# A change to a kernel

A Trainium2 kernel in raw Bass. Each change is traced through the code before it is run; then its result is given, and at the end why.

## The inputs

From the reference program:

~~~python
D_MODEL = 1024
BATCH = 1
SEQ = 512
DEPTH = 1
HEAD_DIM = D_MODEL // 16
RET_HEADS = 8
NSA_HEADS = 8
NSA_KV_GROUPS = 2
HEADS_PER_GROUP = NSA_HEADS // NSA_KV_GROUPS
RET_WIDTH = RET_HEADS * HEAD_DIM
NSA_WIDTH = NSA_HEADS * HEAD_DIM
MIX_WIDTH = RET_WIDTH + NSA_WIDTH
KV_WIDTH = NSA_KV_GROUPS * HEAD_DIM
RET_CHUNK = 128
RET_ROPE_BASE = 10000.0
NSA_ROPE_BASE = 500000.0
ROPE_DIM = HEAD_DIM // 4
CMP_BLOCK = 32
CMP_STRIDE = 16
CMP_HIDDEN = 256
SLC_BLOCK = 64
SLC_TOPK = 16
WINDOW = 512
NSA_QBLK = 64
NEG = -1e30
BIG = 1e9
EPS = 1e-6
SPLITS = (RET_WIDTH, RET_WIDTH, RET_WIDTH, RET_WIDTH, NSA_WIDTH, 6 * KV_WIDTH, 3 * NSA_HEADS, NSA_WIDTH)
PROJ_WIDTH = sum(SPLITS)
CHUNK = 64
HEAD_DIM_2 = 64
H_SB = 8
H_CH = 8
W_SB = H_SB * HEAD_DIM_2
W_CH = H_CH * HEAD_DIM_2
MIX_WIDTH_2 = W_SB + W_CH
LOOKBACK = 8
BAND = (LOOKBACK + 1) * CHUNK
REL_CLIP = 128
Q_BLOCK = 128
D_FF = 2816
PLE_DIM = 256
NEG_INF = -1e30
_drawn_inputs = setup_inputs
def setup_inputs(seed=0):
    out = dict(first_inputs(seed))
    for name, value in second_inputs(seed + 1).items():
        if name != "x":
            out[name + "_2"] = value
    return out
def setup_inputs(seed=0):
    import zlib
    import numpy as np
    out = dict(_drawn_inputs(seed))
    spreads = {}
    factors = {'g_post': 2.729,
     'cmp_pe_k': 8.0,
     'cmp_w1_k': 2.773,
     'cmp_w2_k': 2.838,
     'cmp_pe_v': 4.865,
     'rel_bias_2': 8.0,
     'g_ffn2_pre_2': 2.855,
     'g_ffn2_post_2': 4.161}
    for name, (base, spread) in spreads.items():
        noise = np.random.default_rng([zlib.crc32(name.encode()), seed]).standard_normal(out[name].shape)
        drawn = base * np.exp(spread * noise) if base else spread * noise
        out[name] = __import__('jax').numpy.asarray(drawn.astype(out[name].dtype))
    for name, factor in factors.items():
        out[name] = (out[name] * factor).astype(out[name].dtype)
    return out
~~~

## The kernel

This version passes the check below. Parts that the changes do not touch are left out, as marked.

~~~python
from contextlib import ExitStack
import numpy as np
import concourse.bass as bass
from concourse import mybir
P = 128
SEQ = 512
DM = 1024
KT = DM // P
TT = SEQ // P
HD = 64
NH = 8
FF = 2816
# ... lines 13 to 16 left out
EPS = 1e-6
NEG = -1e30
SCALE = HD ** -0.5
PI = float(np.nextafter(np.float32(np.pi), np.float32(0)))
# ... lines 21 to 26 stand in the diff
I32 = mybir.dt.int32
ALU = mybir.AluOpType
ACT = mybir.ActivationFunctionType
# ... lines 30 to 44 stand in the diff
        base = (base + 63) // 64 * 64
        KB = 1024
        OFF_X = base
        OFF_U = OFF_X + 16 * KB
        OFF_RAW = OFF_U + 32 * KB
        OFF_WH = OFF_RAW + 16 * KB
        OFF_WL = OFF_WH + 8 * KB
        OFF_H = OFF_WL + 8 * KB
        OFF_T = OFF_H + 96 * KB
        OFF_S = OFF_T + 24 * KB
        def at(name, off, shape, dt=F32):
            return nc.alloc_sbuf_tensor_at(name, shape, dt, offset=off)
        X = at("X", OFF_X, [P, KT, SEQ])
        RG = at("RG", OFF_X, [P, 2, 4, SEQ])
        UH = at("UH", OFF_U, [P, KT, SEQ], F32R)
        UL = at("UL", OFF_U + 16 * KB, [P, KT, SEQ], F32R)
        W1 = at("W1", OFF_U, [P, 2, 16, HID])
        Y_U = at("Y_U", OFF_U, [P, KT, SEQ])
        RAW = at("RAW", OFF_RAW, [P, RAW_SLOTS, 1024])
        WH = at("WH", OFF_WH, [P, SPLIT_SLOTS, 1024], F32R)
        WL = at("WL", OFF_WL, [P, SPLIT_SLOTS, 1024], F32R)
        def hb(name, kb, shape, dt=F32):
# ... lines 67 to 72 stand in the diff
        DECAY = hb("DECAY", 48, [P, NH, SEQ])
        QNH, QNL = hb("QNH", 64, [P, 4, SEQ], F32R), hb("QNL", 72, [P, 4, SEQ], F32R)
        KNH, KNL = hb("KNH", 80, [P, 2, SEQ], F32R), hb("KNL", 84, [P, 2, SEQ], F32R)
        VNH, VNL = hb("VNH", 88, [P, 4, 256], F32R), hb("VNL", 92, [P, 4, 256], F32R)
        Y_H = hb("Y_H", 0, [P, KT, SEQ])
        ACC = hb("ACC", 0, [P, TT, SEQ])
        SCB = hb("SCB", 8, [P, TT, NH, 32])
        PTC = hb("PTC", 12, [P, TT, 2, P])
        W2K = hb("W2K", 16, [P, 2, 2, P])
        W2V = hb("W2V", 18, [P, 2, HD])
        HV4 = hb("HV4", 19, [P, 2, 2, 4, 32])
        BD = hb("BD", 21, [P, 2, 4, HD])
        KCF = hb("KCF", 23, [P, 4, 32])
        KCH, KCL = hb("KCH", 24, [P, 32], F32R), hb("KCL", 25, [P, 32], F32R)
        QAH, QAL = hb("QAH", 0, [P, 4, SEQ], F32R), hb("QAL", 8, [P, 4, SEQ], F32R)
        KAH, KAL = hb("KAH", 16, [P, 4, SEQ], F32R), hb("KAL", 24, [P, 4, SEQ], F32R)
        VAH, VAL = hb("VAH", 32, [P, 4, SEQ], F32R), hb("VAL", 40, [P, 4, SEQ], F32R)
        QBH, QBL = hb("QBH", 48, [P, 4, SEQ], F32R), hb("QBL", 56, [P, 4, SEQ], F32R)
        KBH, KBL = hb("KBH", 64, [P, 4, SEQ], F32R), hb("KBL", 72, [P, 4, SEQ], F32R)
        VBH, VBL = hb("VBH", 80, [P, 4, SEQ], F32R), hb("VBL", 88, [P, 4, SEQ], F32R)
        MBH, MBL = hb("MBH", 16, [P, 4, SEQ], F32R), hb("MBL", 24, [P, 4, SEQ], F32R)
        MAH = at("MAH", OFF_U, [P, 4, SEQ], F32R)
        MAL = at("MAL", OFF_U + 8 * KB, [P, 4, SEQ], F32R)
        BIAS = at("BIAS", OFF_U + 16 * KB, [P, NH, SEQ])
        SPH = at("SPH", OFF_U, [P, 2048], F32R)
        SPL = at("SPL", OFF_U + 8 * KB, [P, 2048], F32R)
        EP = hb("EP", 0, [P, KT, SEQ])
        YE = hb("YE", 32, [P, KT, SEQ])
        T = [at(f"T{n}", OFF_T + n * 2 * KB, [P, SEQ]) for n in range(12)]
        FC = [at(f"FC{n}", OFF_T + (4 + 2 * n) * 2 * KB, [P, 16, 2, NC]) for n in range(2)]
# ... lines 103 to 108 stand in the diff
        PTL = at("PTL", OFF_T + 8 * KB, [P, 2, SEQ], F32R)
        top = [OFF_S]
        def small(name, shape, dt=F32):
            n = int(np.prod(shape[1:])) * (2 if dt == BF16 else 4)
            t = at(name, top[0], shape, dt)
            top[0] += (n + 31) // 32 * 32
            return t
        CONST = small("CONST", [P, 3, P])
        IDENT, SWAP, ONES = CONST[:, 0, :], CONST[:, 1, :], CONST[:, 2, :]
        TRI = small("TRI", [P, 2, P], F32R)
        IDB = small("IDB", [P, P], BF16)
# ... lines 120 to 129 stand in the diff
        HIDT = small("HIDT", [P, 2, 2, 62])
        RT = small("RT", [P, TT])
        STAT = small("STAT", [P, 8, NH])
# ... lines 133 to 147 stand in the diff
        w_hi, w_lo, mm = sem("w_hi"), sem("w_lo"), sem("mm")
        class Chain:
            def __init__(self, eng, name):
                self.eng, self.sem, self.n = eng, sem(name), 0
            def done(self, ins):
                self.n += 1
                ins.then_inc(self.sem, 1)
                self.eng.wait_ge(self.sem, self.n)
        class Event:
            def __init__(self, name):
                self.sem, self.n = sem(name), 0
            def mark(self, ins):
                self.n += 1
                ins.then_inc(self.sem, 1)
                return ins
        def wait(eng, s, value):
            if value > 0:
                eng.wait_ge(s.sem if isinstance(s, Event) else s, value)
        uses, last = {}, {}
        def use(phase, index, bank, event, value):
            uses[phase, index] = (bank, last.get(bank))
            last[bank] = (event, value)
        def plan_banks():
# ... lines 171 to 180 left out
            for first, up, down, s, n0 in (("p2", "f1", "d1", 1, 0), ("p6", "f2", "d2", 5, FT)):
                if first == "p6":
                    for n in range(16):
                        use("p5", n, n % 4, E["p5_q"], n + 1)
                for m in range(8):
                    use(first, m, m % 4, E["x_sq"], 8 * s + m + 1)
# ... lines 187 to 189 left out
                for m in range(8):
                    use(down, m, m % 4, E["x_sq"], 8 * (s + 2) + m + 1)
# ... lines 192 to 194 left out
                use("pg", m, m % 4, E["pl_s"], m + 1)
        def mm3(out, lh, ll, rh, rl, start, stop):
            nc.tensor.matmul(out, lh, rh, start=start, stop=False)
# ... lines 198 to 204 stand in the diff
            "ada_gate gate_cols "
            "sb_z sb_m sb_l sb_sp sb_spm sb_sph sb_spl sb_zz sb_p sb_pm sb_hi sb_lo sb_pv "
            "p5_q p5_hi p5_lo p5_vhi p5_vlo rt_tr rt "
# ... lines 208 to 210 left out
        f_g, f_s, f_u, f_h, f_hh, f_hl = (sem(n) for n in "f_g f_s f_u f_h f_hh f_hl".split())
# ... lines 212 to 215 left out
        SBN.update(bank=lambda i: B[4 + i % 2], before=lambda i: i - 1, mh=MAH)
        BDN.update(bank=lambda i: B[3], before=lambda i: i, mh=MBH)
# ... lines 218 to 220 left out
        ROT_LO = ([QRL[:, j, :] for j in range(4)] + [KRL[:, j, :] for j in range(4)]
                  + [QNL[:, j, :] for j in range(4)] + [KNL[:, j, :] for j in range(2)])
        P5_KIND = ([None] * 8 + [TOK] * 4) * 2
        P5_HI = [W[:, j, :] for W in (QAH, KAH, QBH, KBH) for j in range(4)]
        P5_LO = [W[:, j, :] for W in (QAL, KAL, QBL, KBL) for j in range(4)]
        P5_SCALE = ([SCALE] * 4 + [1.0] * 4) * 2
        def sb_slot(h, kj):
            return 1536 if kj == 0 else (h % 2) * 768 + {3: 0, 2: P, 1: 3 * P}[kj]
        def nsa_unit(i, kind, h):
            g, j, L = h // 4, h % 4, (i + 1) * P
            rows, cols = slice(64 * g, 64 * g + 64), slice(i * P, (i + 1) * P)
            o = slice(kind * P + g * HD, kind * P + (g + 1) * HD)
            return {"L": L, "e": 2 * i + kind, "q": (QNH[rows, j, cols], QNL[rows, j, cols]),
                    "k": (KNH[rows, kind, 0:L], KNL[rows, kind, 0:L]), "mask": MASKB[:, 0, :], "bias": None,
                    "v": lambda b: (VNH[:, b, o], VNL[:, b, o])}
        def band_unit(i, h):
            L = (i + 1) * P
            rows, cols = slice(64 * (h % 2), 64 * (h % 2) + 64), slice(i * P, (i + 1) * P)
            o = slice(h * HD, (h + 1) * HD)
            return {"L": L, "e": i, "q": (QBH[rows, h // 2, cols], QBL[rows, h // 2, cols]),
                    "k": (KBH[rows, h // 2, 0:L], KBL[rows, h // 2, 0:L]), "mask": MASKB[:, 1, :],
# ... lines 242 to 244 left out
        BAND_UNITS = [band_unit(i, h) for i in range(TT) for h in range(NH)]
        block = ctx.enter_context(nc.Block())
        @block.sync
# ... lines 248 to 266 stand in the diff
                sp.dma_start(a["out"][k * P:(k + 1) * P], X[:, k, :]).then_inc(out_done, 16)
            sp.wait_ge(out_done, 16 * KT)
        @block.gpsimd
# ... lines 270 to 276 stand in the diff
            fetch(VEC2[:, :], a["vec2"], const_here)
# ... lines 278 to 283 stand in the diff
                fetch(W1[:, kv, :, :], a["w1"][kv], w1_here)
            wait(pool, E["ret_s"], 32)
            fetch(W2K[:, :, :, :], a["w2k"], w2_here)
            fetch(W2V[:, :, :], a["w2v"], w2_here)
            wait(pool, E["gn_m"], 4)
            wait(pool, at_m, 4)
            for k in range(2):
                fetch(X[:, 4 * k:4 * k + 4, :], a["x"][4 * k * P:(4 * k + 4) * P].rearrange("(k p) n -> p k n", p=P), x_again)
            def add_to_residual(b):
                for k in range(KT):
                    wait(pool, E["u_t"], 8 * b + k + 1)
                    x_new.mark(nc.gpsimd.tensor_tensor(X[:, k, :], X[:, k, :], T[10 + k % 2][:, :], ALU.add))
# ... lines 296 to 299 left out
            fetch(BIAS[:, :, :], a["bias"], bias_here)
            fetch(T[7][:, :], a["gout"][0:1].partition_broadcast(P), bias_here)
            wait(pool, E["p5_q"], 16)
            wait(pool, E["p5_vlo"], 8)
            fetch(T[6][:, :], a["gout"][1:2].partition_broadcast(P), bias_here)
            def drop_later(tile, done):
                done.mark(nc.gpsimd.affine_select(out=tile[:, 0:P], in_=tile[:, 0:P], pattern=[[1, P]],
# ... lines 307 to 317 left out
            fetch(PLT[:, :, :], a["p"].rearrange("(k p) n -> p k n", p=P), ple_here)
            add_to_residual(4)
            add_to_residual(5)
        @block.scalar
        def _(act):
# ... lines 323 to 330 stand in the diff
            def squares(src, s, k, first=8):
                wait(act, E["x_stats"], 8 * s + k - 1)
                return E["x_sq"].mark(f(T[first + k % 2][:, :], src, ACT.Square))
# ... lines 334 to 349 stand in the diff
                wait(act, E["u_t"], k + 1)
                E["u_hi"].mark(f(UH[:, k, :], T[10 + k % 2][:, :], ACT.Identity, bias=MOD[:, k:k + 1]))
            rot = 0
            for d in range(32):
# ... lines 354 to 357 left out
                bank = B[uses["p1", d][0]] if kind != TOK else None
                if kind == ROT:
                    E["q_copy"].mark(f(T[8 + P1_ROT[d] % 2][:, :], bank[:, :], ACT.Copy))
                elif kind == GATE:
                    E["gates"].mark(f(RG[:, d // 16, d % 4, :], bank[:, :], ACT.Silu))
# ... lines 363 to 380 left out
            E["cmp_silu"].mark(f(HIDT[:, :, :, :], B[7][:, 0:256].rearrange("p (a b n) -> p a b n", a=2, b=2)[:, :, :, 0:62], ACT.Silu))
# ... lines 382 to 393 left out
            def softmax_units(units, tag, evacuated, finish):
                N = len(units)
                for n in range(N + 6):
                    if n < N:
# ... lines 398 to 402 left out
                        tag["exp"].mark(f(T[n % 2][:, 0:L], B[4 + n % 2][:, 0:L], ACT.Exp,
                                          bias=NMAX[:, n % 4:n % 4 + 1], accum_out=SUMS[:, e % 3, h:h + 1]))
# ... lines 405 to 418 left out
            def project_out(phase, d0, s, Y):
                for m in range(8):
                    hi_of_weights(d0 + m + 2)
                    act.wait_ge(mm, d0 + m + 1)
                    bank = B[uses[phase, m][0]]
                    f(Y[:, m, :], bank[:, :], ACT.Copy)
                    squares(bank[:, :], s, m)
                rms(s, B[4], T[7])
            def prepare(b, s, scale):
                for k in range(KT):
                    wait(act, x_new, 8 * (b - 1) + k + 1)
                    kw = {} if scale is None else {"scale": scale[:, k:k + 1]}
                    E["u_hi"].mark(f(UH[:, k, :], X[:, k, :], ACT.Copy, **kw))
                    if s is not None:
                        squares(X[:, k, :], s, k)
# ... lines 434 to 440 stand in the diff
                        act.wait_ge(raw_here[nxt], i * 16 + 16 * (c4 + 1 + (j >= 2)))
                        act.wait_ge(mm, i * 4 + (d0 + j + 1))
                        f(WH[:, j % 2, :], RAW[:, nxt, :], ACT.Copy).then_inc(w_hi, 1)
                        if j % 2 == 0:
                            act.wait_ge(f_g, i * 2 + (n0 + j // 2 + 1))
                            f(T[2 + j // 2][:, :], T[j // 2][:, :], ACT.Silu).then_inc(f_s, 1)
# ... lines 447 to 449 left out
            def mlp_down(phase, d0, s):
                for c in range(24):
                    hi_of_weights(d0 + c + 2)
                    if c % 3 == 2:
                        act.wait_ge(mm, d0 + c + 1)
                        m = c // 3
                        bank = B[uses[phase, m][0]]
                        f(Y_U[:, m, :], bank[:, :], ACT.Copy)
                        squares(bank[:, :], s, m)
                rms(s, B[4], T[7])
            project_out("p2", D_P2, 1, Y_H)
            prepare(1, 2, VECS[:, V_F1PRE:V_F1PRE + 8])
            mlp_up(D_F1, 0)
            mlp_down("d1", D_D1, 3)
            prepare(2, 4, VECS[:, V_MPRE:V_MPRE + 8])
            n = 0
            for c in range(24):
# ... lines 467 to 473 left out
                        for t in range(TT):
                            E["p5_vhi"].mark(f(VH[:, t, :], B[4 + t][:, :], ACT.Copy, scale=RT[:, t:t + 1]))
                else:
# ... lines 477 to 482 stand in the diff
                    h, kj = u // 4, 3 - u % 4
                    L, o = SEQ - P * kj, sb_slot(h, kj)
                    wait(act, E["sb_spm"], u + 1)
                    wait(act, E["sb_zz"], 4 * h if kj == 0 else 4 * (h - 1))
                    E["sb_sph"].mark(f(SPH[:, o:o + L], T[2 + u % 2][:, 0:L], ACT.Copy))
                if n < 32:
                    L = P * (n % 4 + 1)
                    wait(act, E["sb_m"], n + 1)
                    chain.done(f(T[n % 2][:, 0:L], T[n % 2][:, 0:L], ACT.Exp))
# ... lines 492 to 504 left out
            def head_norm(tag, src, i, MH):
                f(T[5][:, :], src, ACT.Square, accum_out=STAT[:, 0, i:i + 1]).then_inc(tag["sq"].sem, 1)
                act.wait_ge(tag["sq"].sem, i + 1)
                tag["std"].mark(f(STAT[:, 1, i:i + 1], STAT[:, 0, i:i + 1], ACT.Sqrt, scale=1.0 / SEQ, bias=EPS))
                wait(act, tag["tr"], i + 1)
                tag["hi"].mark(f(MH[:, :, i * P:(i + 1) * P], tag["bank"](i)[:, :].rearrange("p (k q) -> p k q", k=4), ACT.Copy))
# ... lines 511 to 531 left out
            for m in range(9):
# ... lines 533 to 539 left out
                if m >= 1:
                    wait(act, pl_y, m)
                    squares(YE[:, m - 1, :], 8, m - 1)
            rms(8, B[4], T[7])
        @block.vector
        def _(dve):
            chain = Chain(dve, "dve_chain")
            v = nc.vector
            tt, ts, stt = v.tensor_tensor, v.tensor_scalar, v.scalar_tensor_tensor
            def lo_of_weights(d):
                dve.wait_ge(w_hi, d + 1)
                tt(WL[:, d % 2, :], RAW[:, d % 4, :], WH[:, d % 2, :], ALU.subtract).then_inc(w_lo, 1)
            def rstd(s, tile):
# ... lines 553 to 559 stand in the diff
            dve.wait_ge(pos_here, 16)
            chain.done(v.tensor_copy(T[10][:, :], POSI[:, :]))
            for n in range(2):
                r, q = T[8 + n][:, :], T[7][:, :]
                chain.done(ts(r, T[10][:, :], COLS[:, n:n + 1], None, ALU.mult))
                chain.done(ts(q, r, 1.0 / TWO_PI, ROUND, ALU.mult, ALU.add))
                chain.done(ts(q, q, ROUND, None, ALU.subtract))
                for part in TWO_PI_PARTS:
                    chain.done(stt(r, q, -part, r, ALU.mult, ALU.add))
                E["angle"].mark(ts(r, r, PI, -PI, ALU.min, ALU.max))
            for n in range(2):
                wait(dve, E["sines"], 2 * n + 2)
# ... lines 572 to 580 stand in the diff
                    wait(dve, E["u_lo"], k - 1)
                    E["u_t"].mark(stt(T[10 + k % 2][:, :], X[:, k, :], GS[:, k:k + 1], T[6][:, :], ALU.mult, ALU.mult))
                if k >= 1:
                    wait(dve, E["u_hi"], k)
                    E["u_lo"].mark(stt(UL[:, k - 1, :], T[10 + (k - 1) % 2][:, :], MOD[:, k - 1:k], UH[:, k - 1, :],
                                       ALU.add, ALU.subtract))
            lo_of_weights(0)
            lo_of_weights(1)
            for d in range(32):
# ... lines 590 to 595 stand in the diff
                    bank = B[uses["p1", d][0]]
                    for g in range(2):
                        rows = slice(64 * g, 64 * g + 64)
                        tok = bank[rows, :].rearrange("p (n r) -> p r n", r=16)
                        for l2 in range(2):
                            for part in range(2):
                                pe = PE2[rows, kv, 16 * part + l2:16 * part + 16:2]
                                ins = tt(FC[kv][64 * l2:64 * l2 + 64, 8 * part:8 * part + 8, g, :],
                                         tok[:, l2:16:2, part:part + NC],
                                         pe.unsqueeze(2).broadcast_to([64, 8, NC]), ALU.add)
# ... lines 606 to 613 left out
                if d and P1_KIND[d - 1] == ROT:
# ... lines 615 to 618 left out
                    tt(T[10][:, :], T[8 + r % 2][:, :], C[:, :], ALU.mult)
                    chain.done(tt(T[11][:, :], B[3][:, :], S[:, :], ALU.mult))
                    E["q_rot"].mark(tt(T[10][:, :], T[10][:, :], T[11][:, :], ALU.add))
                    wait(dve, E["q_hi"], r + 1)
                    E["q_lo"].mark(stt(ROT_LO[r], T[10][:, :], ROT_HI[r][1], ROT_HI[r][0], ALU.mult, ALU.subtract))
            dve.wait_ge(decay_here, 16)
            for n in range(33):
                if n < 32:
# ... lines 627 to 629 left out
                    E["ret_p"].mark(tt(T[n % 2][:, 0:L], B[4 + n % 3][:, 0:L], DECAY[:, h, 0:L], ALU.mult))
# ... lines 631 to 636 left out
            v.memset(KCF[:, :, :], 0.0)
            v.memset(BD[:, :, :, :], 0.0)
            chain.done(v.memset(HV4[:, :, :, :, :], 0.0))
# ... lines 640 to 648 stand in the diff
                tt(KCF[rows, 1, 0:NC], B[6][rows, g * NC:(g + 1) * NC], T[2][rows, NC:SEQ:16], ALU.mult)
                chain.done(tt(KCF[rows, 2, 0:NC], B[6][rows, 64 + g * NC:64 + (g + 1) * NC], T[3][rows, NC:SEQ:16], ALU.mult))
                chain.done(tt(KCF[rows, 0, 0:NC], KCF[rows, 1, 0:NC], KCF[rows, 2, 0:NC], ALU.add))
            chain.done(v.tensor_copy(KCH[:, :], KCF[:, 0, :]))
            E["cmp_kl"].mark(tt(KCL[:, :], KCF[:, 0, :], KCH[:, :], ALU.subtract))
            for g in range(2):
                for j in range(4):
                    rows = slice(32 * j, 32 * j + 32)
                    E["cmp_bd"].mark(v.tensor_copy(BD[rows, g, j, :], B[6][rows, P + HD * g:P + HD * (g + 1)]))
            wait(dve, E["ret_pv"], 32)
            for i in range(TT):
# ... lines 660 to 662 left out
                chain.done(v.tensor_reduce(STAT[:, 0, :], o3, AX.X, ALU.add))
                chain.done(ts(STAT[:, 1, :], STAT[:, 0, :], -1.0 / HD, None, ALU.mult))
                wait(dve, E["gn_tr"], i - 1)
                E["gn_x"].mark(tt(x3, o3, STAT[:, 1, :].unsqueeze(2).broadcast_to([P, NH, HD]), ALU.add))
                wait(dve, E["gn_sq"], i + 1)
                E["gn_var"].mark(v.tensor_reduce(STAT[:, 2, :], T[2 + i % 2][:, :].rearrange("p (h e) -> p h e", h=NH), AX.X, ALU.add))
                wait(dve, E["gn_std"], i + 1)
                chain.done(v.reciprocal(STAT[:, 4, :], STAT[:, 3, :]))
                E["gn_y"].mark(tt(x3, x3, STAT[:, 4, :].unsqueeze(2).broadcast_to([P, NH, HD]), ALU.mult))
                wait(dve, E["gn_tr"], i + 1)
                wait(dve, E["gn_lo"], i)
                E["gn_m"].mark(tt(TM[:, :, :], B[7][:, :].rearrange("p (k q) -> p k q", k=4), RG[:, 0, :, cols], ALU.mult))
# ... lines 675 to 677 left out
            def over_heads(which, heads):
                return CMASK[:, which, :, :].unsqueeze(2).broadcast_to([P, TT, heads, 32])
# ... lines 680 to 736 left out
            def prepare(b, Y, gain, s_y, s_x, scale):
                rstd(s_y, T[7])
                for k in range(KT + 1):
# ... lines 740 to 742 left out
                    if k >= 1 and b < 5:
                        wait(dve, E["u_hi"], 8 * b + k)
# ... lines 745 to 751 left out
            def mlp_up(d0, n0):
                with dve.Fori(0, 11) as i:
                    for j in range(4):
                        nxt = (j + 2) % 4
                        dve.wait_ge(w_hi, i * 4 + (d0 + j + 3))
                        tt(WL[:, j % 2, :], RAW[:, nxt, :], WH[:, j % 2, :], ALU.subtract).then_inc(w_lo, 1)
                        at_n = n0 + j // 2 + 1
                        if j % 2 == 0:
                            tt(T[j // 2][:, :], B[j][:, :], T[6][:, :], ALU.mult).then_inc(f_g, 1)
                        else:
                            tt(T[4][:, :], B[j][:, :], T[6][:, :], ALU.mult).then_inc(f_u, 1)
                            dve.wait_ge(f_u, i * 2 + at_n)
                            dve.wait_ge(f_s, i * 2 + at_n)
                            tt(T[5][:, :], T[4][:, :], T[2 + j // 2][:, :], ALU.mult).then_inc(f_h, 1)
# ... lines 766 to 770 left out
            wait(dve, E["gate_cols"], 1)
# ... lines 772 to 822 left out
            def head_norm(tag, src, gain, i, ML):
# ... lines 824 to 829 left out
                bank = tag["bank"](i)[:, :].rearrange("p (k q) -> p k q", k=4)
                MH = tag["mh"]
                tag["lo"].mark(tt(ML[:, :, cols], bank, MH[:, :, cols], ALU.subtract))
# ... lines 833 to 835 left out
            def band_evacuate(e):
                o, w = by_head(B[e % 2][:, :], STAT[:, 2, :])
                band_ev.mark(tt(T[2 + e % 2][:, :].rearrange("p (h e) -> p h e", h=NH), o, w, ALU.mult))
# ... lines 839 to 846 left out
            prepare(3, Y_H, VECS[:, V_MPOST:V_MPOST + 8], 5, 6, VEC2[:, V2_F2PRE:V2_F2PRE + 8])
            mlp_up(D_F2, 22)
            chain.done(ts(SC[:, :], VEC2[:, V2_F2POST:V2_F2POST + 8], 0.5, None, ALU.mult))
# ... lines 850 to 853 left out
            prepare(4, Y_U, SC, 7, None, None)
            for c in range(2):
                lo_of_weights(D_PL + c + 2)
            for m in range(8):
                if m + 2 < 8:
                    lo_of_weights(D_PL + 2 + m + 2)
                wait(dve, E["pl_s"], m + 1)
                pl_y.mark(tt(YE[:, m, :], EP[:, m, :], T[m % 2][:, :], ALU.mult))
            prepare(5, YE, VEC2[:, V2_PLE:V2_PLE + 8], 8, None, None)
        @block.tensor
        def _(pe):
            mat = nc.tensor.matmul
            def stats(s, k, bank, first=8):
                wait(pe, E["x_sq"], 8 * s + k + 1)
                E["x_stats"].mark(mat(bank[:, :], ONES, T[first + k % 2][:, :], start=(k == 0), stop=(k == KT - 1)))
            def wtile(W, d, n, width=P):
                return W[:, d % 2, n * width:(n + 1) * width]
            def bank_of(phase, n):
                bank, freed = uses[phase, n]
# ... lines 873 to 886 stand in the diff
                    if each is not None:
                        each(k)
                    ins = mm3(out[:, :], wtile(WH, d, k), wtile(WL, d, k), uh(k), ul(k), k == 0, k == KT - 1)
# ... lines 890 to 892 left out
                if each is not None:
                    each(KT, True)
            def token_chunk(d, q, N):
                pe.wait_ge(w_lo, d + 1)
                for kk in range(2):
                    k = 2 * q + kk
                    for t in range(TT):
                        cols = slice(t * P, (t + 1) * P)
                        ins = mm3(B[4 + t][:, 0:N], UH[:, k, cols], UL[:, k, cols], wtile(WH, d, kk, N), wtile(WL, d, kk, N),
# ... lines 902 to 912 stand in the diff
                    if d % 4 == 0:
                        wait(pe, E["v_lo"], 4 if d > 16 else 0)
                    token_chunk(d, d % 4, 512 if d < 16 else 280)
                else:
                    out = bank_of("p1", d)
                    feature_chunk(d, out, *u_in, each=(lambda k, after=False: None if after else wait(pe, E["u_lo"], k + 1)) if d == 0 else None)
                if d and P1_KIND[d - 1] == ROT:
# ... lines 920 to 922 left out
                    E["q_swap"].mark(mat(B[3][:, :], SWAP, T[8 + r % 2][:, :], start=True, stop=True))
# ... lines 924 to 928 left out
            for n in range(32 + 2):
                if n < 32:
                    h, kj = n // 4, n % 4
                    rows, cols = slice(64 * (h % 2), 64 * (h % 2) + 64), slice(kj * P, (kj + 1) * P)
                    L = SEQ - P * kj
                    wait(pe, E["ret_p"], n - 2)
                    E["ret_s"].mark(mm3(B[4 + n % 3][:, 0:L], KRH[rows, h // 2, cols], KRL[rows, h // 2, cols],
                                        QRH[rows, h // 2, kj * P:], QRL[rows, h // 2, kj * P:], True, True))
# ... lines 937 to 948 left out
            for kv in range(2):
                for hf in range(2):
                    for lp in range(16):
                        ins = mat(B[7][:, (2 * kv + hf) * 64:(2 * kv + hf) * 64 + 62], W1[:, kv, lp, hf * P:(hf + 1) * P],
# ... lines 953 to 959 stand in the diff
                for hf in range(2):
                    mat(B[6][:, 64 * swapped:64 * swapped + 62], W2K[:, hf, swapped, :], HIDT[:, 0, hf, :],
                        start=(hf == 0), stop=(hf == 1))
            wait(pe, E["cmp_dup"], 2)
            for g in range(2):
                for hf in range(2):
                    ins = mat(B[6][:, P + HD * g:P + HD * (g + 1)], HV4[:, hf, g, :, :], W2V[:, hf, :],
                              start=(hf == 0), stop=(hf == 1))
            E["cmp_kv"].mark(ins)
            def transposes(bank, tile):
                for k in range(4):
                    ins = nc.tensor.transpose(bank[:, k * P:(k + 1) * P], tile[:, k * P:(k + 1) * P], IDENT)
                return ins
            for i in range(TT):
# ... lines 974 to 980 stand in the diff
                    g, j = h // 4, h % 4
                    rows, cols = slice(64 * g, 64 * g + 64), slice(i * P, (i + 1) * P)
                    o = i * P + 32 * j
                    ins = mm3(B[4 + g][:, o:o + 32], QNH[rows, j, cols], QNL[rows, j, cols], KCH[rows, :], KCL[rows, :],
# ... lines 985 to 989 left out
            for i in range(TT):
# ... lines 991 to 997 left out
                for g in range(2):
                    ins = mat(B[(7, 3)[i % 2]][:, g * 256:(g + 1) * 256], PTC[:, i, g, :], BD[:, g, :, :], start=True, stop=True)
                E["cmp_o"].mark(ins)
            wait(pe, E["cmp_acc"], TT)
            def softmax_units(units, tag, evacuated, ring, finish):
                N = len(units)
                for n in range(N + 6):
                    if n < N:
# ... lines 1006 to 1010 left out
                        if x["bias"] is not None:
                            mat(S[:, 0:L], IDENT, x["bias"], start=False, stop=False)
# ... lines 1013 to 1050 left out
            def first_of(b, s):
                def each(k, after=False):
                    if not after:
                        wait(pe, E["u_lo"], 8 * b + k + 1)
# ... lines 1055 to 1057 left out
            def mlp_up(phase, d0, n0, b, s):
# ... lines 1059 to 1061 left out
                with pe.Fori(1, 11) as i:
                    for j in range(4):
                        pe.wait_ge(w_lo, i * 4 + (d0 + j + 1))
# ... lines 1065 to 1068 left out
            def mlp_down(phase, d0, s, hidden):
                for m in range(8):
                    out = bank_of(phase, m)
                    for part in range(3):
                        d = d0 + 3 * m + part
                        pe.wait_ge(w_lo, d + 1)
# ... lines 1075 to 1088 left out
            for c in range(24):
# ... lines 1090 to 1100 left out
                if c == 0:
                    wait(pe, E["x_rstd"], 5)
# ... lines 1103 to 1106 left out
            for n in range(32 + 4):
                if n < 32:
                    h, kj = n // 4, 3 - n % 4
                    rows, cols = slice(64 * (h % 2), 64 * (h % 2) + 64), slice(kj * P, (kj + 1) * P)
# ... lines 1111 to 1152 left out
            for c in range(2):
                pe.wait_ge(w_lo, D_PL + c + 1)
# ... lines 1155 to 1160 left out
            for m in range(8):
                out = bank_of("pg", m)
                feature_chunk(D_PL + 2 + m, out, *u_in,
                              each=(lambda k, after=False: None if after else wait(pe, E["u_lo"], 32 + k + 1)) if m == 0 else None)
# ... lines 1165 to 1190 left out
def feature_tiles(w):
    K, M = w.shape
    return w.reshape(K // P, P, M // P, P).transpose(2, 1, 0, 3).reshape(M // P, P, K)
# ... lines 1194 to 1197 left out
def down_tiles(w):
    t = feature_tiles(w)
# ... lines 1200 to 1203 left out
def layout(inp):
    w_in, w_in2 = inp["w_in"][0], inp["w_in_2"][0]
    pair = np.r_[0:8, 16:40, 8:16, 40:64]
    heads = lambda first, order, perm: np.concatenate([first + HD * h + perm for h in order])
    plain = np.arange(HD)
    nq = heads(2048, [0, 4, 1, 5, 2, 6, 3, 7], pair)
# ... lines 1210 to 1228 stand in the diff
        ffn(inp["w_ffn2_gate_2"][0], inp["w_ffn2_up_2"][0]), down_tiles(inp["w_ffn2_down_2"][0]),
        pp, feature_tiles(inp["w_ple_gate_2"][0])])
    vec = lambda *names: np.concatenate([vector_tiles(inp[n][0]) for n in names], 1)
    w2k = inp["cmp_w2_k"][0]
    doubled = lambda perm: w2k[:, np.r_[perm, perm]].reshape(2, P, P).transpose(1, 0, 2)
    pe2 = np.stack([np.tile(inp[n][0].T, (2, 1)) for n in ("cmp_pe_k", "cmp_pe_v")], 1)
# ... lines 1235 to 1243 stand in the diff
        "w1": np.stack([inp[n][0].reshape(16, P, HID).transpose(1, 0, 2) for n in ("cmp_w1_k", "cmp_w1_v")]),
        "w2k": np.stack([doubled(pair), doubled(np.r_[pair[32:], pair[:32]])], 2),
        "w2v": inp["cmp_w2_v"][0].reshape(2, P, HD).transpose(1, 0, 2),
        "bias": inp["rel_bias_2"][0][:, dist].transpose(1, 0, 2),
        "p": inp["p_2"][0, 0].T,
    }
def kernel(**inputs):
# ... lines 1251 to 1257 stand in the diff
         for k, v in arrays.items()}
    a["out"] = nc.dram_tensor("out", (DM, SEQ), F32, kind="ExternalOutput").ap()
    build(nc, a)
    r = run(nc, [{"in_" + k: v for k, v in arrays.items()}], core_ids=[0])
    return np.ascontiguousarray(r.results[0]["out"].T)[None]
~~~

## The check

Each version is built for the chip and then run in the instruction-level simulator with its race detector on. The run must end, and the outputs must be finite and agree with the reference within bounds. A version can fail by a data race, a semaphore race, a deadlock, NaN or inf, wrong values, a read of memory that it has not written, or a refusal by the build. The simulator fills memory that was never written with NaN and refuses most reads of bytes that still belong to an earlier tile. The race detector takes semaphore waits and drains, with what follows from them, as order. Queue order serves between TensorE's matmuls and transposes, except in the row-tile case below; on another engine it does not order a compute instruction's write after an earlier compute instruction's read, whatever the distance. It also counts as data races, when nothing orders them, two engines on one PSUM bank and 32-partition quadrant, reads included; two matmuls from different row tiles of one tiling mode into one bank and quadrant; and two Pool instructions in which different Q7 cores both read or both write the same 16 partitions, the cores being counted from each operand's start partition. A wait on an engine's compute instruction covers its earlier compute instructions. Most reads of SBUF or PSUM bytes last written under another tensor's name are refused, padding included.

## Change 1, to the kernel above

~~~diff
--- before.py
+++ after.py
@@ -21,6 +21,7 @@
 TWO_PI = 2 * np.pi
 ROUND = 1.5 * 2.0 ** 23
 TWO_PI_PARTS = (6.28125, 0.0019350051879882812, TWO_PI - 6.28125 - 0.0019350051879882812)
+EXP_LN_SET, SILU_SET = 6, 18
 F32 = mybir.dt.float32
 F32R = mybir.dt.float32r
 BF16 = mybir.dt.bfloat16
@@ -30,15 +31,12 @@
 AX = mybir.AxisListType
 D_P1, D_P2, D_F1, D_D1, D_P5, D_P6, D_F2, D_D2, D_PL = 0, 32, 40, 84, 108, 132, 140, 184, 208
 N_DENSE = 218
-ADA1, ADA2 = 16, 8
-N_CHUNK = N_DENSE + ADA1 + ADA2
-ADA_GATE_C = ADA1 + 32
+ADA = 24
+ADA_GROUP = 4
 RAW_SLOTS = 4
 SPLIT_SLOTS = 2
 ROT, TOK, GATE, CMP = "rot", "tok", "gate", "cmp"
 P1_KIND = [ROT] * 8 + [TOK] * 4 + [GATE] * 4 + [ROT] * 4 + [CMP] * 2 + [ROT] * 2 + [TOK] * 4 + [GATE] * 4
-def stream_index(d):
-    return d + ADA1 + (ADA2 if d >= 32 else 0)
 def build(nc, a):
     with ExitStack() as ctx:
         base = nc.sbuf_base
@@ -67,6 +65,7 @@
             return at(name, OFF_H + kb * KB, shape, dt)
         HH = hb("HH", 0, [P, FT, SEQ], F32R)
         HL = hb("HL", 44, [P, FT, SEQ], F32R)
+        WADA = hb("WADA", 0, [P, ADA, DM])
         QRH, QRL = hb("QRH", 0, [P, 4, SEQ], F32R), hb("QRL", 8, [P, 4, SEQ], F32R)
         KRH, KRL = hb("KRH", 16, [P, 4, SEQ], F32R), hb("KRL", 24, [P, 4, SEQ], F32R)
         VRH, VRL = hb("VRH", 32, [P, 4, SEQ], F32R), hb("VRL", 40, [P, 4, SEQ], F32R)
@@ -103,6 +102,7 @@
         AH = [at(f"AH{n}", OFF_T + (8 + n) * 2 * KB, [P, SEQ], F32R) for n in range(2)]
         AL = [at(f"AL{n}", OFF_T + (10 + n) * 2 * KB, [P, SEQ], F32R) for n in range(2)]
         POSI = at("POSI", OFF_T + 11 * 2 * KB, [P, SEQ], I32)
+        CROW = at("CROW", OFF_T + 4 * 2 * KB, [P, DM])
         TM = at("TM", OFF_T + 4 * 2 * KB, [P, 4, P])
         PLT = at("PLT", OFF_T, [P, 2, SEQ])
         PTH = at("PTH", OFF_T + 4 * KB, [P, 2, SEQ], F32R)
@@ -120,10 +120,11 @@
         MASKB = small("MASKB", [P, 2, P], BF16)
         CMASK = small("CMASK", [P, 2, TT, 32])
         COLS = small("COLS", [P, 4])
-        VECS = small("VECS", [P, 80])
+        VECS = small("VECS", [P, 72])
         MOD = small("MOD", [P, 24])
         GS = small("GS", [P, 8])
         SC = small("SC", [P, 8])
+        DOTS = small("DOTS", [P, ADA])
         GC = small("GC", [P, 8])
         GLS = small("GLS", [P, TT, 24])
         PE2 = small("PE2", [P, 2, 32])
@@ -133,15 +134,16 @@
         NMAX = small("NMAX", [P, 4])
         SUMS = small("SUMS", [P, 3, NH])
         assert top[0] <= nc.sbuf_usable_end, (top[0], nc.sbuf_usable_end)
-        V_C, V_BADA, V_GPRE, V_GPOST = 0, 8, 32, 40
-        V_F1PRE, V_F1POST, V_MPRE, V_MPOST = 48, 56, 64, 72
+        V_BADA, V_GPRE, V_GPOST = 0, 24, 32
+        V_F1PRE, V_F1POST, V_MPRE, V_MPOST = 40, 48, 56, 64
         VEC2 = small("VEC2", [P, 24])
         V2_F2PRE, V2_F2POST, V2_PLE = 0, 8, 16
         B = [nc.alloc_psum_tensor(f"B{n}", [P, SEQ], F32) for n in range(8)]
         def sem(name):
             return ctx.enter_context(nc.semaphore(name))
         raw_here = [sem(f"raw_here{n}") for n in range(RAW_SLOTS)]
-        ada_used = sem("ada_used")
+        ada_here = [sem(f"ada_here{n}") for n in range(ADA // ADA_GROUP)]
+        c_here, vecs_here = sem("c_here"), sem("vecs_here")
         const_here, x_here, pos_here = sem("const_here"), sem("x_here"), sem("pos_here")
         x_again, w1_here, decay_here, w2_here = sem("x_again"), sem("w1_here"), sem("decay_here"), sem("w2_here")
         bias_here, ple_here, out_done = sem("bias_here"), sem("ple_here"), sem("out_done")
@@ -198,7 +200,7 @@
             nc.tensor.matmul(out, lh, rl, start=False, stop=False)
             return nc.tensor.matmul(out, ll, rh, start=False, stop=stop)
         E = {n: Event(n) for n in (
-            "silu_c x_sq angle sines tables_ready x_stats x_rms x_rstd u_t u_hi u_lo "
+            "silu_c ada_dot x_sq angle sines tables_ready x_stats x_rms x_rstd u_t u_hi u_lo "
             "q_copy q_swap q_rot q_hi q_lo v_hi v_lo k_flat gates "
             "ret_s ret_p ret_hi ret_lo ret_pv gn_x gn_sq gn_var gn_std gn_y gn_tr gn_m gn_hi gn_lo "
             "cmp_h cmp_silu cmp_dup cmp_kv cmp_kf cmp_kh cmp_kl cmp_bd cmp_s cmp_sub cmp_exp cmp_p cmp_t cmp_tc cmp_o cmp_acc "
@@ -248,19 +250,27 @@
         def _(sp):
             def load(c, slot):
                 sp.dma_start(RAW[:, slot, :], a["stream"][c]).then_inc(raw_here[slot], 16)
+            def load_ada(n):
+                rows = a["w_ada"][n * ADA_GROUP * P:(n + 1) * ADA_GROUP * P]
+                sp.dma_start(WADA[:, n * ADA_GROUP:(n + 1) * ADA_GROUP, :],
+                             rows.rearrange("(m p) k -> p m k", p=P)).then_inc(ada_here[n], 16)
+            sp.dma_start(CROW[:, :], a["c"].partition_broadcast(P)).then_inc(c_here, 16)
+            sp.dma_start(VECS[:, :], a["vecs"]).then_inc(vecs_here, 16)
             for k in range(2):
                 sp.dma_start(X[:, 4 * k:4 * k + 4, :],
                              a["x"][4 * k * P:(4 * k + 4) * P].rearrange("(k p) n -> p k n", p=P)).then_inc(x_here, 16)
+            for n in range(4):
+                load_ada(n)
             for c in range(RAW_SLOTS):
                 load(c, c)
-            for first, end, freed, lag in ((1, 5, ada_used, 3), (5, 13, w_lo, 19), (13, 15, ada_used, 35),
-                                           (15, N_CHUNK // 4, w_lo, 27)):
-                with sp.Fori(first, end) as i:
-                    for j in range(RAW_SLOTS):
-                        sp.wait_ge(freed, 4 * i + j - lag)
-                        load(4 * i + j, j)
-            for c in range(N_CHUNK // 4 * 4, N_CHUNK):
-                sp.wait_ge(w_lo, c - 27)
+            for n in range(4, 6):
+                load_ada(n)
+            with sp.Fori(1, N_DENSE // 4) as i:
+                for j in range(RAW_SLOTS):
+                    sp.wait_ge(w_lo, 4 * i + (j - 3))
+                    load(4 * i + j, j)
+            for c in range(N_DENSE // 4 * 4, N_DENSE):
+                sp.wait_ge(w_lo, c - 3)
                 load(c, c % 4)
             for k in range(KT):
                 wait(sp, x_new, 32 + k + 1)
@@ -270,7 +280,6 @@
         def _(pool):
             def fetch(dst, src, s):
                 pool.dma_start(dst, src).then_inc(s, 16)
-            fetch(VECS[:, :], a["vecs"], const_here)
             fetch(CONST[:, :, :], a["const"], const_here)
             fetch(COLS[:, :], a["cols"], const_here)
             fetch(POSI[:, :], a["positions"].partition_broadcast(P), pos_here)
@@ -278,6 +287,7 @@
             fetch(PE2[:, :, :], a["pe2"], const_here)
             fetch(CMASK[:, :, :, :], a["cmask"], const_here)
             fetch(T[0][:, 0:4 * P], a["tri_mask"], const_here)
+            wait(pool, E["ada_dot"], 16)
             fetch(DECAY[:, :, :], a["decay"], decay_here)
             pool.wait_ge(mm, D_P2)
             for kv in range(2):
@@ -323,8 +333,12 @@
             chain = Chain(act, "act_chain")
             def f(out, in_, func, **kw):
                 return nc.scalar.activation(out, in_, func, **kw)
+            def table_set(which):
+                nc.scalar.add_instruction(mybir.InstLoadActFuncSet(
+                    name=nc.get_next_instruction_name(), engine=mybir.EngineType.Activation, ins=[], outs=[],
+                    act_func_set_id=which))
             def hi_of_weights(d):
-                act.wait_ge(raw_here[d % 4], 16 * (stream_index(d) // 4 + 1))
+                act.wait_ge(raw_here[d % 4], 16 * (d // 4 + 1))
                 if d >= 2:
                     act.wait_ge(mm, d - 1)
                 f(WH[:, d % 2, :], RAW[:, d % 4, :], ACT.Copy).then_inc(w_hi, 1)
@@ -334,16 +348,16 @@
             def rms(s, bank, tile):
                 wait(act, E["x_stats"], 8 * s + 8)
                 E["x_rms"].mark(f(tile[:, :], bank[:, :], ACT.Sqrt, scale=1.0 / DM, bias=EPS))
-            act.wait_ge(const_here, 16 * 7)
-            E["silu_c"].mark(f(SC[:, :], VECS[:, V_C:V_C + 8], ACT.Silu))
+            act.wait_ge(c_here, 16)
+            E["silu_c"].mark(f(CROW[:, :], CROW[:, :], ACT.Silu))
             act.wait_ge(x_here, 32)
             for k in range(KT):
-                squares(X[:, k, :], 0, k, first=4)
+                squares(X[:, k, :], 0, k)
+            rms(0, B[5], T[6])
             for n in range(2):
                 wait(act, E["angle"], n + 1)
                 E["sines"].mark(f(T[2 * n + 1][:, :], T[8 + n][:, :], ACT.Sin))
                 E["sines"].mark(f(T[2 * n][:, :], T[8 + n][:, :], ACT.Sin, scale=0.5))
-            rms(0, B[5], T[6])
             hi_of_weights(0)
             hi_of_weights(1)
             for k in range(KT):
@@ -434,7 +448,8 @@
                 if s is not None:
                     rms(s, B[4], T[6])
             def mlp_up(d0, n0):
-                c4 = (d0 + 24) // 4
+                c4 = d0 // 4
+                table_set(SILU_SET)
                 with act.Fori(0, 11) as i:
                     for j in range(4):
                         nxt = (j + 2) % 4
@@ -477,6 +492,7 @@
                     wait(act, E["p5_q"], n + 1)
                     E["p5_hi"].mark(f(P5_HI[n], T[n % 2][:, :], ACT.Copy))
                     n += 1
+            table_set(EXP_LN_SET)
             for n in range(32 + 3):
                 if 1 <= n <= 32:
                     u = n - 1
@@ -553,7 +569,7 @@
                 wait(dve, E["x_rms"], s + 1)
                 E["x_rstd"].mark(v.reciprocal(tile[:, :], tile[:, :]))
                 wait(dve, E["x_rstd"], s + 1)
-            dve.wait_ge(const_here, 16 * 7)
+            dve.wait_ge(const_here, 16 * 6)
             v.tensor_copy(IDB[:, :], IDENT)
             v.tensor_copy(TRI[:, :, :], T[0][:, 0:2 * P].rearrange("p (a n) -> p a n", a=2))
             v.tensor_copy(MASKB[:, :, :], T[0][:, 2 * P:4 * P].rearrange("p (a n) -> p a n", a=2))
@@ -572,9 +588,18 @@
                 ts(T[2 * n + 1][:, :], T[2 * n + 1][:, :], COLS[:, 2:3], None, ALU.mult)
                 chain.done(tt(T[2 * n][:, :], T[2 * n][:, :], T[2 * n][:, :], ALU.mult))
                 chain.done(ts(T[2 * n][:, :], T[2 * n][:, :], -2.0, 1.0, ALU.mult, ALU.add))
+            def modulation(first, end):
+                for m in range(first, end):
+                    if m % ADA_GROUP == 0:
+                        dve.wait_ge(ada_here[m // ADA_GROUP], 16)
+                    E["ada_dot"].mark(stt(WADA[:, m, :], WADA[:, m, :], 1.0, CROW[:, :], ALU.mult, ALU.mult,
+                                          accum_out=DOTS[:, m:m + 1]))
+                wait(dve, E["ada_dot"], end)
+                chain.done(tt(MOD[:, first:end], DOTS[:, first:end], VECS[:, V_BADA + first:V_BADA + end], ALU.add))
+            wait(dve, E["silu_c"], 1)
+            dve.wait_ge(vecs_here, 16)
+            modulation(0, 16)
             rstd(0, T[6])
-            dve.wait_ge(ada_used, ADA1)
-            chain.done(tt(MOD[:, 0:16], B[4][:, 0:16], VECS[:, V_BADA:V_BADA + 16], ALU.add))
             chain.done(stt(GS[:, :], MOD[:, 8:16], 1.0, VECS[:, V_GPRE:V_GPRE + 8], ALU.add, ALU.mult))
             for k in range(KT + 1):
                 if k < KT:
@@ -590,6 +615,9 @@
                 if d + 2 < 32:
                     lo_of_weights(d + 2)
                 kind = P1_KIND[d]
+                if d == 4:
+                    modulation(16, ADA)
+                    E["gate_cols"].mark(tt(GC[:, :], MOD[:, 16:24], VECS[:, V_GPOST:V_GPOST + 8], ALU.mult))
                 if kind == CMP:
                     dve.wait_ge(mm, d + 1)
                     kv = d - 20
@@ -640,9 +668,6 @@
             for hf in range(2):
                 src = HIDT[:, 1, hf, :].rearrange("p (g n) -> p g n", g=2).unsqueeze(2).broadcast_to([P, 2, 4, NC])
                 E["cmp_dup"].mark(v.tensor_copy(HV4[:, hf, :, :, 0:NC], src))
-            dve.wait_ge(ada_used, ADA1 + ADA2)
-            chain.done(tt(MOD[:, 16:24], B[5][:, 0:8], VECS[:, V_BADA + 16:V_BADA + 24], ALU.add))
-            E["gate_cols"].mark(tt(GC[:, :], MOD[:, 16:24], VECS[:, V_GPOST:V_GPOST + 8], ALU.mult))
             wait(dve, E["cmp_kv"], 1)
             for g in range(2):
                 rows = slice(64 * g, 64 * g + 64)
@@ -873,14 +898,6 @@
                 if freed is not None:
                     wait(pe, *freed)
                 return B[bank]
-            def modulation(c0, c1, bank):
-                for c in range(c0, c1):
-                    at_c = c if c < ADA1 else c + 32
-                    pe.wait_ge(raw_here[at_c % 4], 16 * (at_c // 4 + 1))
-                    for k in range(KT):
-                        ins = mat(bank[:, c - c0:c - c0 + 1], RAW[:, at_c % 4, k * P:(k + 1) * P], SC[:, k:k + 1],
-                                  start=(k == 0), stop=(k == KT - 1))
-                    ins.then_inc(ada_used, 1)
             def feature_chunk(d, out, uh, ul, each=None):
                 pe.wait_ge(w_lo, d + 1)
                 for k in range(KT):
@@ -902,11 +919,9 @@
                                   k == 0, k == KT - 1)
                 ins.then_inc(mm, 1)
             u_in = (lambda k: UH[:, k, :]), (lambda k: UL[:, k, :])
-            pe.wait_ge(const_here, 16 * 7)
+            pe.wait_ge(const_here, 16 * 6)
             for k in range(KT):
-                stats(0, k, B[5], first=4)
-            wait(pe, E["silu_c"], 1)
-            modulation(0, ADA1, B[4])
+                stats(0, k, B[5])
             for d in range(32):
                 kind = P1_KIND[d]
                 if kind == TOK:
@@ -953,7 +968,6 @@
                                   FC[kv][:, lp, :, :], start=(lp == 0), stop=(lp == 15))
             E["cmp_h"].mark(ins)
             wait(pe, E["ret_p"], 32)
-            modulation(ADA1, ADA1 + ADA2, B[5])
             pe.wait_ge(w2_here, 32)
             wait(pe, E["cmp_silu"], 1)
             for swapped in range(2):
@@ -974,7 +988,6 @@
                 wait(pe, E["gn_y"], i + 1)
                 wait(pe, E["gn_lo"], i)
                 E["gn_tr"].mark(transposes(B[7], T[i % 2]))
-            wait(pe, E["gate_cols"], 1)
             wait(pe, E["cmp_kl"], 1)
             for i in range(TT):
                 for h in range(NH):
@@ -1210,19 +1223,16 @@
     kv = lambda n, perm: heads(2560 + P * n, [0, 1], perm)
     tok = np.concatenate([kv(3, plain), kv(5, plain), 3328 + np.arange(24)])
     ffn = lambda g, u: np.stack([feature_tiles(g), feature_tiles(u)], 1).reshape(44, P, 1024)
-    ada = feature_tiles(inp["w_ada"][0])
     proj2 = []
     for b in range(2):
         at = 1536 * b
         proj2 += [feature_tiles(w_in2[:, at:at + 1024]), token_tiles(w_in2[:, at + 1024:at + 1536])]
     pp = inp["w_ple_proj_2"][0].reshape(2, P, 2, 4, P).transpose(2, 1, 3, 0, 4).reshape(2, P, 1024)
     stream = np.concatenate([
-        ada[:16],
         feature_tiles(w_in[:, 0:1024]), token_tiles(w_in[:, 1024:1536]), feature_tiles(w_in[:, 1536:2048]),
         feature_tiles(w_in[:, nq]),
         feature_tiles(w_in[:, np.concatenate([kv(0, plain), kv(1, plain), kv(2, pair), kv(4, pair)])]),
         token_tiles(w_in[:, tok]), feature_tiles(w_in[:, 3352:3864]),
-        ada[16:],
         feature_tiles(inp["w_out"][0]),
         ffn(inp["w_ffn1_gate_2"][0], inp["w_ffn1_up_2"][0]), down_tiles(inp["w_ffn1_down_2"][0]),
         *proj2, feature_tiles(inp["w_out_2"][0]),
@@ -1235,9 +1245,11 @@
     dist = np.clip(np.arange(P)[:, None] + 3 * P - np.arange(SEQ)[None, :], -P, P) + P
     return {
         "stream": stream,
+        "w_ada": inp["w_ada"][0].T,
+        "c": inp["c"],
         "x": inp["x"][0].T,
         "positions": inp["positions"][0:1],
-        "vecs": vec("c_row", "b_ada", "g_pre", "g_post", "g_ffn1_pre_2", "g_ffn1_post_2", "g_mix_pre_2", "g_mix_post_2"),
+        "vecs": vec("b_ada", "g_pre", "g_post", "g_ffn1_pre_2", "g_ffn1_post_2", "g_mix_pre_2", "g_mix_post_2"),
         "vec2": vec("g_ffn2_pre_2", "g_ffn2_post_2", "g_ple_post_2"),
         "gout": np.stack([inp["g_out_sb_2"][0], inp["g_out_ch_2"][0]]),
         "pe2": pe2,
@@ -1251,7 +1263,6 @@
     import concourse.bacc as bacc
     from concourse.bass_utils import run_bass_kernel_spmd as run
     inp = {k: np.asarray(v) for k, v in inputs.items()}
-    inp["c_row"] = inp["c"]
     arrays = {k: np.ascontiguousarray(v) for k, v in {**layout(inp), **constants()}.items()}
     nc = bacc.Bacc("TRN2", target_bir_lowering=False, num_devices=1)
     a = {k: nc.dram_tensor("in_" + k, v.shape, mybir.dt.from_np(v.dtype), kind="ExternalInput").ap()
~~~

### Trace

1. Hunks in order.
 - Constants: `EXP_LN_SET`, `SILU_SET`, `ADA = 24`, `ADA_GROUP = 4`; `stream_index` goes.
 - `WADA` [P, 24, 1024] takes all 96 KiB at OFF_H. `CROW` [P, 1024] sits on T[4] and T[5].
 - `VECS` shrinks to 72 columns, `DOTS` is added, and the V_ offsets move.
 - `ada_here[0..5]`, `c_here` and `vecs_here` replace `ada_used`; the event `ada_dot` is added.
 - SP: new loads of CROW, VECS and WADA, and one ring loop on `w_lo`.
 - Pool: the VECS fetch goes; the DECAY fetch waits on `ada_dot` 16.
 - ACT: `table_set`, plain chunk numbers, silu on CROW, squares of X with the default `first=8`, `rms(0)` before the sines, `c4 = d0 // 4`.
 - DVE: const count 6, dot-product `modulation`, `gate_cols` at d == 4.
 - PE: the matmul modulation and its waits go; `stats(0, k, B[5])` uses the default `first`.
 - Host: the stream loses the ada tiles; `w_ada` and `c` become inputs.

2. RAW ring. Does the shorter stream keep its counts? `Fori(1, N_DENSE // 4)` is 1..53, so chunks 4..215; the tail does 216 and 217. First trip, chunk 4 waits `w_lo` 1, the subtraction of chunk 0, which itself followed `w_hi` of chunk 0. A middle trip, chunk 100, waits 97. The last, chunk 217, waits 214, chunk 213. `hi_of_weights(d)` waits 16*(d//4+1), the load of d into its slot. In `mlp_up`, d0 = 40 gives c4 = 10: at i = 0, j = 0 chunk 42 needs 16*11, and j = 2, chunk 44, needs 16*12. For d0 = 140, c4 = 35, and chunk 142 needs 16*36. All agree.

3. Const count. The fetches left on `const_here` are CONST, COLS, VEC2, PE2, CMASK and T[0], six. `16 * 6` on DVE and PE matches. VECS is covered by `dve.wait_ge(vecs_here, 16)` before its first read. The V_ offsets run 0, 24, 32, 40, 48, 56, 64, matching the seven vectors in `vec(...)` (24 + 6*8 = 72).

4. WADA against its overlays. Row m occupies bytes 4m..4m+4 KiB. DECAY at 48 to 64 KiB covers rows 12..15, and `wait(pool, E["ada_dot"], 16)` precedes its fetch. QRH at 0 is written after `q_rot`, which DVE issues after `modulation(0, 16)` and its wait. QNH at 64 KiB is rows 16 and 17; these belong to rotations from d = 16, while `modulation(16, ADA)` runs at d == 4 and waits `ada_dot` 24. DMA group n = 4 waits on nothing, but the bytes have no earlier tenant. No overlap remains open.

5. The dot product. The stt reads WADA row and CROW, both SBUF and both starting at partition 0, writes in place with an identical pattern, and sends a sum to `DOTS[:, m:m+1]`. The reader waits on the `ada_dot` completion. By the Trainium skill's VectorE page, a same-engine read after write needs that semaphore; `wait(dve, E["ada_dot"], end)` supplies it. The host passes `w_ada.T`, so row m*128+p dotted with silu(c) is the old matmul's value.

6. CROW. SP writes it, ACT applies Silu in place after `c_here`, and DVE reads after `silu_c`. It is on T[4] and T[5], where X's squares used to go (`first=4`). FC0 reuses it at d = 20 on DVE, after the `ada_dot` 24 wait. Within CROW itself this is ordered, but the squares had to move.

7. Where did the squares go? `squares(X[:, k, :], 0, k)` writes `T[first + k % 2]` with first = 8: T[8] for k = 0, 2, 4, 6 and T[9] for k = 1, 3, 5, 7. PE's `stats(0, k, B[5])` reads the same two tiles. The question is who else holds T[8] and T[9] at the start. DVE has `r, q = T[8 + n][:, :], T[7][:, :]`, followed by `chain.done(ts(r, T[10][:, :], COLS[:, n:n + 1], None, ALU.mult))`. For n = 0 that writes T[8], for n = 1 T[9], and the in-place stt steps rewrite them.

8. Does anything order the two? List DVE's waits before the first `ts(r, ...)`: `const_here` 16*6, `pos_here` 16, and the chain semaphore after the copy into T[10]. The lines from the const wait to the angle loop are all printed; none waits on `x_sq`, `x_stats` or `x_rms`. The `x_rms` wait is inside `rstd(0, T[6])`, after the sines and modulation. `const_here` and `pos_here` are raised by Pool DMAs that wait on nothing from ACT.
 On the other side, ACT before the squares waits `c_here` and `x_here`, both SP DMAs, and inside `squares` `x_stats` from PE. PE waits `const_here` and `x_sq`. None of these follows from DVE's angles.
 So ACT's k = 0 write of T[8] and DVE's first write of T[8] have no path between them in either direction. PE's reads of T[8] and DVE's writes are likewise unordered.

9. Does moving `rms(0, B[5], T[6])` ahead of the sines close it? It makes ACT's sines follow all eight squares and all stats, so ACT's reads of the angles come after its own use of T[8] and T[9]. It does nothing to hold back DVE's writes, which need only the Pool loads. If DVE runs first, the squares overwrite the angles before Sin reads them; if later, PE may sum angles. The suspicion stands, and the order of the queues gives no help across engines.

10. Deadlock check. `rms(0)` needs `x_stats` 8 from PE, which needs X, CONST and squares only; DVE's wait on `sines` 2 comes after ACT's rms, with no return path. `gate_cols` now appears at d == 4, before DVE's own wait on it ahead of `prepare(1, ...)`; the PE wait on it is removed together with its B[5] tenant. The cycle question closes.

11. `table_set` adds an ACT instruction with an integer set id; the Trainium skill's ScalarE page says a load selects by integer and that a function missing from the active set gives garbage. Whether ids 6 and 18 are the named sets is not shown, so nothing is rested on that. Net growth in small tiles is 64 bytes, a trivial amount.

12. Weighing. The ring, counts, WADA overlays and dot product close. The unordered writes of T[8] and T[9] by ACT and DVE exist on every schedule, at the start of the run, ahead of any output comparison; corrupted angles or statistics would only follow from them. The forecast is a data race on those tiles.

Verdict before the run: it fails with a data race (chance of passing: 4 in 100).

### Result

The version was refused by the build.

~~~text
AssertionError: Valid range for Sin on the Scalar Engine is [-3.141592653589793, 3.141592653589793], got 3.8561258
~~~

## Trying a fix

Steps 7 to 9 found it: the unordered squares of X in T[8] and T[9] overwrite the clamped angles. Sin, limited to 3.141592653589793, therefore reads 3.8561258, a value that `ts(r, r, PI, -PI, ALU.min, ALU.max)` cannot leave. The angle writes must follow the last `stats` read.

~~~diff
--- before.py
+++ after.py
@@ -576,4 +576,5 @@
             dve.wait_ge(pos_here, 16)
             chain.done(v.tensor_copy(T[10][:, :], POSI[:, :]))
+            wait(dve, E["x_stats"], 8)
             for n in range(2):
                 r, q = T[8 + n][:, :], T[7][:, :]
~~~

`x_stats` 8 means that all eight squares were written and summed, so DVE's angles come after both uses of T[8] and T[9]. The squares and PE's sums need only DMA data and each other, so no cycle arises. Later `x_stats` increments belong to the next statistics, far behind this wait. No space is added. The remaining risk is a second fault hidden by the early stop, such as the table set ids or the new WADA overlay. Chance of passing: 84 in 100.

The patched version passed the check.

The run confirms that ordering the angles after the squares removes the fault; it was not on a chip. The patch cures it and keeps the change, giving up the overlap of DVE's angle work with the squares. "The angle writes must follow the last `stats` read" is too strong: separate bytes would also do, for instance those of Y_U, idle until `u_hi` writes UH there. That place was not tested.

## Why change 1 failed

The deciding rule comes from the message: Sin accepts only a bounded operand. ACT waits for `E["angle"]`, so it cannot read an unfinished angle, but that wait does not keep its own earlier squares out of the tile.

Before the change, `first=4` kept squares and angles apart, in T[4] and T[5] against T[8] and T[9]. CROW took the first two tiles.

On a chip. The build refuses this version, so no program exists and nothing reaches a chip.

The trace in hindsight. Steps 7 to 9 reached the true cause; the wrong step is 12, which forecast "a data race on those tiles". Step 9 had already written "the squares overwrite the angles before Sin reads them" but stopped there. Step 12 did not carry the overwritten value into Sin. The printed clamp to `PI`, with `PI` taken as the float just below pi, shows that Sin's operand is meant to stay in a narrow range, and squares of X are not bounded by it.

The timing also pointed that way: the squares wait for `x_here`, both halves of X (2 MiB), while the angles need only small Pool fetches. The code of the failing version does not fix this order.

Whether the race detector would also have objected was not shown, since the range assertion ended the check first. Step 12's claim that the unordered pair exists on every schedule holds; its inference about which report comes first does not. The patched version passed with one added wait on `x_stats`, which bears out step 8's missing path.

To carry over. When a change moves scratch to other tiles, list every engine that writes or reads them, and find the wait that orders each write with the other engines' uses of the same bytes. Where no wait does, note the first consumer of each value. If that consumer checks its operand's range, as Sin does here, carry the overwritten value into it before naming the failure.
